# A change to a kernel

A Trainium2 kernel in Tile for eight cores. Each change is traced through the code before it is run; then its result is given, and at the end why.

## The inputs

From the reference program:

~~~python
D_MODEL = 1024
BATCH = 1
SEQ = 512
DEPTH = 1
FOX_HEADS = 8
FOX_HEAD_DIM = 64
FOX_WIDTH = FOX_HEADS * FOX_HEAD_DIM
FOX_Q_BLOCK = 128
MOBA_HEADS = 8
MOBA_HEAD_DIM = 64
MOBA_WIDTH = MOBA_HEADS * MOBA_HEAD_DIM
MOBA_BLOCK = 256
MOBA_TOPK = 3
MOBA_Q_CHUNK = 16
MLSTM_HEADS = 4
MLSTM_QK_DIM = 64
MLSTM_V_DIM = 128
MLSTM_QK_WIDTH = MLSTM_HEADS * MLSTM_QK_DIM
MLSTM_V_WIDTH = MLSTM_HEADS * MLSTM_V_DIM
MLSTM_CHUNK = 64
MLSTM_CONV = 4
N_BRANCHES = 3
BRANCH_WIDTH = 512
RMS_EPS = 1e-6
NEG = -1e30
SPLIT_SIZES = (
    FOX_WIDTH, FOX_WIDTH, FOX_WIDTH, FOX_WIDTH, FOX_HEADS,
    MOBA_WIDTH, MOBA_WIDTH, MOBA_WIDTH, MOBA_WIDTH,
    2 * MLSTM_QK_WIDTH, MLSTM_V_WIDTH, MLSTM_V_WIDTH, MLSTM_V_WIDTH,
    MLSTM_HEADS, MLSTM_HEADS,
    N_BRANCHES * D_MODEL,
)
IN_WIDTH = int(sum(SPLIT_SIZES))
SPLIT_POINTS = tuple(int(v) for v in np.cumsum(SPLIT_SIZES)[:-1])
kernel_name = "hybrid_fox_moba_mlstm_gated_parallel"
_drawn_inputs = setup_float32
def setup_float32(seed: int = 0) -> dict:
    key = jax.random.key(0)
    ks = jax.random.split(key, 12)
    f32 = jnp.float32
    x = jax.random.normal(ks[0], (BATCH, SEQ, D_MODEL), f32)
    norm_g = 1.0 + 0.02 * jax.random.normal(ks[1], (DEPTH, D_MODEL), f32)
    w_in = jax.random.normal(ks[2], (DEPTH, D_MODEL, IN_WIDTH), f32) * D_MODEL ** -0.5
    fox_b_f = (jnp.linspace(1.0, 4.0, FOX_HEADS, dtype=f32)[None, :]
               + 0.05 * jax.random.normal(ks[3], (DEPTH, FOX_HEADS), f32))
    mlstm_conv_w = jax.random.normal(ks[4], (DEPTH, MLSTM_CONV, 2 * MLSTM_QK_WIDTH), f32) * MLSTM_CONV ** -0.5
    mlstm_b_i = 0.1 * jax.random.normal(ks[5], (DEPTH, MLSTM_HEADS), f32)
    mlstm_b_f = (jnp.linspace(3.0, 6.0, MLSTM_HEADS, dtype=f32)[None, :]
                 + 0.05 * jax.random.normal(ks[6], (DEPTH, MLSTM_HEADS), f32))
    mlstm_head_g = 1.0 + 0.02 * jax.random.normal(ks[7], (DEPTH, MLSTM_V_WIDTH), f32)
    w_branch = jax.random.normal(ks[8], (DEPTH, N_BRANCHES, BRANCH_WIDTH, D_MODEL), f32) * BRANCH_WIDTH ** -0.5
    w_out = jax.random.normal(ks[9], (DEPTH, D_MODEL, D_MODEL), f32) * (0.5 * D_MODEL ** -0.5)
    final_norm_g = 1.0 + 0.02 * jax.random.normal(ks[10], (D_MODEL,), f32)
    return {"x": x, "norm_g": norm_g, "w_in": w_in, "fox_b_f": fox_b_f,
            "mlstm_conv_w": mlstm_conv_w, "mlstm_b_i": mlstm_b_i, "mlstm_b_f": mlstm_b_f,
            "mlstm_head_g": mlstm_head_g, "w_branch": w_branch, "w_out": w_out,
            "final_norm_g": final_norm_g}
def setup_float32(seed=0):
    import zlib
    import numpy as np
    out = dict(_drawn_inputs(seed))
    spreads = {}
    factors = {'norm_g': 7.118, 'mlstm_b_i': 8.0, 'mlstm_head_g': 8.0, 'final_norm_g': 2.92}
    for name, (base, spread) in spreads.items():
        noise = np.random.default_rng([zlib.crc32(name.encode()), seed]).standard_normal(out[name].shape)
        drawn = base * np.exp(spread * noise) if base else spread * noise
        out[name] = __import__('jax').numpy.asarray(drawn.astype(out[name].dtype))
    for name, factor in factors.items():
        out[name] = (out[name] * factor).astype(out[name].dtype)
    return out
def setup_inputs():
    return {k: jnp.asarray(v).astype(jnp.bfloat16) for k, v in setup_float32(0).items()}
~~~

## The kernel

This version passes the check below. Lines that stand in the diff are not repeated here, as marked.

~~~python
import numpy as np
import concourse.bass as bass
from concourse import mybir
from concourse.libnrt import PhysicalAddress, get_dma_mask_from_physical, logical_to_physical_core_id
ALU = mybir.AluOpType
AF = mybir.ActivationFunctionType
ET = mybir.EngineType
BF = mybir.dt.bfloat16
F32 = mybir.dt.float32
FH = mybir.dt.float16
AX = mybir.AxisListType
NEG = -1e30
GROUP = [list(range(8))]
OFF = dict(aq=0, ak=512, av=1024, az=1536, af=2048, bq=2056, bk=2568, bv=3080, bz=3592,
           cq=4104, ck=4360, cv=4616, co=5128, cz=5640, ci=6152, cf=6156, g=6160)
def input_shard_spec():
# ... lines 17 to 23 stand in the diff
        "mlstm_head_g": (None, e),
        "w_branch": (None, None, None, e),
    }
def _tables():
    rows = np.zeros((8, 512), np.float16)
    sel = np.zeros((8, 8), np.float32)
    k = np.arange(512, dtype=np.float32)
    for h in range(8):
        rows[h] = (2.0 ** -(h + 1.0)) * k
        sel[h, h // 2 * 2:h // 2 * 2 + 2] = 1.0
    return rows, sel
def kernel(tc, ins, outs):
    nc = tc.nc
    V, S, P, T, D = nc.vector, nc.scalar, nc.gpsimd, nc.tensor, nc.sync
    x = ins["x"][0]
    w = ins["w_in"][0]
    rows_np, sel_np = _tables()
    t_rows = nc.inline_tensor(rows_np, name="t_rows")
    t_sel = nc.inline_tensor(sel_np, name="t_sel")
    def after(inst, dep, sync=True):
        kind = mybir.DependencyClass.Sync if sync else mybir.DependencyClass.NoSync
        tc.add_manual_dep(inst.ins, dep.ins.name, mybir.DependencyInfo(kind, mybir.DependencyReason.DATA), reason="hold")
    with tc.sbuf_pool(name="sb", bufs=1) as pool, tc.psum_pool(name="ps", bufs=8) as pp, \
            tc.manual_schedule(engines={ET.PE, ET.Activation, ET.DVE, ET.SP}):
        def sb(shape, dt=BF, name=None):
            return pool.tile(shape, dt, name=name)
        def ps(shape=(128, 512), dt=F32):
            return pp.tile(list(shape), dt, name="ps", tag="ps")
        def allgather(out, src, stream):
            with tc.collective(replica_groups=GROUP, shared_outs=[out], sems=1, stream=stream) as cc:
                (recv,) = cc.sems
                send = cc.remote_dma_broadcast_einops(out, src, remote_sem=recv, repeat="R p f -> S p R f")
                cc.wait_inc(recv, send, acquire=[out])
            return send
        kF = sb([128, 512], FH, name="kF")
        qF = sb([128, 512], FH, name="qF")
        kM = sb([128, 512], FH, name="kM")
        qM = sb([128, 512], FH, name="qM")
        def gather(outs_, srcs, stream):
            with tc.collective(replica_groups=GROUP, shared_outs=outs_, sems=len(outs_), stream=stream) as cc:
                for arm in tc.SwitchCoreId([ET.Pool], n=128):
                    rank = arm.logical % 8
                    chip = arm.logical - rank
                    def addr(r):
                        return PhysicalAddress.from_phys(logical_to_physical_core_id(chip + r))
                    def route(r):
                        return get_dma_mask_from_physical(addr(r).phys, addr(0).phys)
                    to = addr(0)
                    for out, src, recv in zip(outs_, srcs, cc.sems):
                        cc.remote_dma(out[:, rank], src, remote_sem=recv, pid=to.pnc, routing_id=to.rid, dma_engine_mask=route(rank))
                    if rank == 0:
                        for out, recv in zip(outs_, cc.sems):
# ... lines 76 to 82 stand in the diff
        wv = sb([128, 8, 208], name="wv")
        S.preload_act_table_set("natural_log_exp_and_others")
        wrm = sb([128, 512], name="wrm")
        V.memset(wrm[:], 1.0)
        ones_f = sb([128, 128], F32, name="ones_f")
        V.memset(ones_f[:], 1.0)
        zero_f = sb([128, 128], F32, name="zero_f")
        V.memset(zero_f[:], 0.0)
        idf = sb([128, 128], F32, name="idf")
        tri = sb([128, 128], FH, name="tri")
        ones_h = sb([128, 128], FH, name="ones_h")
        V.memset(ones_h[:], 1.0)
        V.memset(kM[64:66, :], 0.0)
        V.memset(qM[64:66, :], 0.0)
        mask = sb([128, 128], name="mask")
        idb = sb([128, 128], name="idb")
        P.affine_select(idb[:], wrm[:, 0:128], [[1, 128]], ALU.is_equal, 0.0, base=0, channel_multiplier=-1)
        P.affine_select(idf[:], ones_f[:], [[1, 128]], ALU.is_equal, 0.0, base=0, channel_multiplier=-1)
        idh = sb([128, 128], FH, name="idh")
        P.affine_select(mask[:], zero_f[:], [[-1, 128]], ALU.is_ge, NEG, base=0, channel_multiplier=1)
        tri_i = P.affine_select(tri[:], ones_h[:], [[1, 128]], ALU.is_ge, 0.0, base=0, channel_multiplier=-1)
        brow = sb([128, 3], name="brow")
        for j, nm in enumerate(("fox_b_f", "mlstm_b_f", "mlstm_b_i")):
            after(P.dma_start(out=brow[:, j:j + 1], in_=ins[nm][:, :].broadcast_to([128, 1])), tri_i, False)
        ones_r = sb([1, 128], name="ones_r")
        mhalf = sb([128, 4], F32, name="mhalf")
        lnc = sb([128, 3], F32, name="lnc")
        def wload(dst, off, width):
            return D.dma_start(out=dst, in_=w[:, bass.ds(off, width)].rearrange("(k p) c -> p k c", p=128))
        wfl = sb([128, 16], name="wfl")
        wload(wv[:, :, 0:64], pid * 64 + OFF["av"], 64)
        fcols = w[bass.ds(pid * 128, 128), 1024:9232].rearrange("p (g c) -> p g c", g=2)[:, :, 1024:1032]
        D.dma_start(out=wfl[:].rearrange("p (g c) -> p g c", g=2), in_=fcols)
        for n, c in enumerate(("bv", "cv")):
            wload(wv[:, :, n * 64 + 64:n * 64 + 128], pid * 64 + OFF[c], 64)
        cw = sb([4, 128], name="cw")
        cwd = ins["mlstm_conv_w"][0]
        D.dma_start(out=cw[:].rearrange("t (g c) -> t g c", g=2), in_=cwd.rearrange("t (g c) -> t g c", g=2)[:, :, bass.ds(hp * 64, 64)])
        wc = sb([128, 8, 128], name="wc")
        w_hold = wload(wc[:, :, 0:64], hp * 64 + OFF["cq"], 64)
        wload(wc[:, :, 64:128], hp * 64 + OFF["ck"], 64)
        wq = sb([128, 8, 128], name="wq")
        wload(wq[:, :, 0:64], pid * 64 + OFF["aq"], 64)
        wload(wq[:, :, 64:128], pid * 64 + OFF["bq"], 64)
        wk = sb([128, 8, 128], name="wk")
        wload(wk[:, :, 0:64], pid * 64 + OFF["ak"], 64)
        wload(wk[:, :, 64:128], pid * 64 + OFF["bk"], 64)
        D.dma_start(out=kM[64:65, :], in_=t_rows[bass.ds(pid, 1), :])
        sel = sb([128, 8], F32, name="sel")
        D.dma_start(out=sel[:], in_=t_sel[bass.ds(pid, 1), :].broadcast_to([128, 8]))
        grow = sb([1, 64], name="grow")
        D.dma_start(out=grow[:], in_=ins["mlstm_head_g"][:, :])
        wz = sb([128, 8, 256], name="wz")
        for n, c in enumerate(("co", "az", "bz", "cz")):
            wload(wz[:, :, n * 64:(n + 1) * 64], pid * 64 + OFF[c], 64)
        wg = sb([128, 3, 8, 128], name="wg")
        for n in (2, 0, 1):
            wload(wg[:, n], pid * 128 + (OFF["g"] + n * 1024), 128)
        wbr = ins["w_branch"][0]
        wbc = sb([128, 8, 128], name="wbc")
        for h in range(2):
            D.dma_start(out=wbc[h * 64:(h + 1) * 64], in_=wbr[2].rearrange("(r p) d -> p r d", p=64))
        wba = sb([128, 8, 128], name="wba")
        for n in range(2):
            D.dma_start(out=wba[n * 64:(n + 1) * 64], in_=wbr[n].rearrange("(r p) d -> p r d", p=64))
        wo = sb([128, 8, 1024], name="wo")
        wor = ins["w_out"][0].rearrange("(r p) e -> p r e", p=128)
        for q in range(4):
            D.dma_start(out=wo[:, 2 * q:2 * q + 2], in_=wor[:, 2 * q:2 * q + 2])
# ... lines 152 to 158 stand in the diff
        va = sb([128, 4, 3, 65], name="va")
        warm = ps()
        for j in range(4):
            T.matmul(warm[:], wrm[:, 0:128], wrm[:], start=True, stop=True)
        gcol = sb([128, 8], F32, name="gcol")
        gcol_p = ps((128, 8), BF)
        ss1 = sb([64, 2], F32, name="ss1")
        jka = sb([64, 512], name="jka")
        jkb = sb([64, 512], name="jkb")
        x_p = ps((128, 8, 64), BF)
        T.transpose(gcol_p[:], gn8[:], idb[0:8, 0:8])
        for k in range(8):
            T.transpose(x_p[:, k], xs[:, k * 128:(k + 1) * 128], idb[0:64, 0:64])
        S.activation(jka[:], xs[:, 0:512], AF.Square, accum_out=ss1[:, 0:1])
        V.memset(lnc[:, 1:2], float(np.log(32.0)))
        V.tensor_tensor_reduce(jkb[:], xs[:, 512:1024], xs[:, 512:1024], 1.0, 1024e-6, ALU.mult, ALU.add, accum_out=ss1[:, 1:2])
        V.tensor_copy(gcol[:], gcol_p[:])
        ln1 = sb([64, 1], F32, name="ln1")
        rs1 = sb([64, 1], F32, name="rs1")
        S.activation(ln1[:], ss1[:, 0:1], AF.Ln, bias=ss1[:, 1:2])
        S.activation(rs1[:], ln1[:], AF.Exp, bias=lnc[0:64, 1:2], scale=-0.5)
        hT = [sb([128, 8, 4, 64], FH, name=f"hT{h}") for h in range(2)]
        colr = sb([64, 8, 1], F32, name="colr")
        allgather(wv[:, :, 192:208], wfl[:], "w")
        for h in range(2):
            hs = sb([128, 4, 64], FH, name=f"hs{h}")
            ev = V.tensor_tensor(hs[:], x_p[:, h * 4:h * 4 + 4], gcol[:, h * 4:h * 4 + 4].unsqueeze(2).broadcast_to([128, 4, 64]), ALU.mult)
            allgather(hT[h][:].rearrange("p r k t -> p r (k t)"), hs[:].rearrange("p k t -> p (k t)"), f"h{h}")
            if h == 0:
                allgather(colr[:], rs1[:], "r")
        V.tensor_copy(idh[:], idf[:])
        vpid = V.partition_id()
        vhp = V.snap(vpid // 2)
        idb2 = sb([128, 128], name="idb2")
        V.memset(ones_r[:], 1.0)
        V.memset(mhalf[:], -0.5)
        V.memset(lnc[:, 0:1], float(np.log(2.0)))
        V.memset(lnc[:, 2:3], 1024e-6)
        after(w_hold, ev)
        V.tensor_scalar(idb2[:], idf[:], 2.0, None, ALU.mult)
        V.memset(qF[64:66, :], 1.0)
        V.memset(qF[64:65, :], 64.0)
        V.memset(qM[64:65, :], 1.0)
        V.memset(cqs[:, 0:3], 0.0)
        V.memset(va[:, :, :, 64:65], 2.0)
        vall = [sb([64, 8, 256], name=f"vall{h}") for h in range(4)]
        pair4 = sb([128, 4, 32], F32, name="pair4")
        V.tensor_reduce(pair4[:, 0, :], idf[:].rearrange("p (q t) -> p t q", q=4), AX.X, ALU.add)
        for q in range(1, 4):
            V.tensor_copy(pair4[:, q, :], pair4[:, 0, :])
        def hk(k):
            return hS[k // 4][:, :, k % 4, :]
        def tok_mm(out, i, rhs, ks, stop):
            for k in ks:
                for e in range(2):
                    T.matmul(out[e * 64:(e + 1) * 64, :], hT[k // 4][:, 2 * i + e, k % 4, :], rhs[:, k, :], start=(k == 0),
                             stop=(stop and k == 7))
        warm2 = ps()
        for j in range(10):
            T.matmul(warm2[:], wrm[:, 0:128], wrm[:], start=True, stop=True)
        def v_mm(i, half):
            tok_mm(a_p[i], i, wv, range(half * 4, half * 4 + 4), True)
        def c_mm(q, wt, ks):
            for k in ks:
                T.matmul(q[:], wt[:, k, :], hk(k), start=(k == 0), stop=(k == 7))
        a_p = [ps((128, 208)) for i in range(4)]
        for i in range(4):
            v_mm(i, 0)
        dgr = sb([64, 8, 64], FH, name="dgr")
        V.tensor_tensor(dgr[:], idh[0:64, 0:64].unsqueeze(1).broadcast_to([64, 8, 64]), colr[:].broadcast_to([64, 8, 64]), ALU.mult)
        rcol = sb([128, 4], F32, name="rcol")
        rhalf = sb([128, 4], F32, name="rhalf")
        for z in range(2):
            V.tensor_copy(rcol[z * 64:(z + 1) * 64, :], colr[:].rearrange("p (i e) o -> p e (i o)", e=2)[:, z])
        r_p = ps((128, 8, 64))
        T.matmul(r_p[:], ones_h[0:64, :], dgr[:], start=True, stop=True)
        rrow = sb([128, 8, 64], FH, name="rrow")
        S.activation(rrow[:], r_p[:], AF.Copy)
        hS = [sb([128, 8, 4, 64], FH, name=f"hS{h}") for h in range(2)]
        for h in range(2):
            for z in range(2):
                (P if h and z else V).tensor_tensor(hS[h][:, :, 2 * z:2 * z + 2, :], hT[h][:, :, 2 * z:2 * z + 2, :],
                                                    rrow[:].unsqueeze(2).broadcast_to([128, 8, 2, 64]), ALU.mult)
        for i in range(4):
            v_mm(i, 1)
            S.activation(va[:, i, :, 0:64], a_p[i][:, 0:192].rearrange("p (n c) -> p n c", c=64), AF.Copy, scale=rcol[:, i:i + 1])
        V.tensor_scalar(rhalf[:], rcol[:], 0.5, None, ALU.mult)
        cq_p = ps()
        c_mm(cq_p, wc, range(4))
        cwc = sb([128, 4], F32, name="cwc")
        cw_p = ps((128, 4), BF)
        T.transpose(cw_p[:], cw[:], idb[0:4, 0:4])
        c_mm(cq_p, wc, range(4, 8))
        q_p = ps()
        c_mm(q_p, wq, range(4))
        fcol = sb([128, 3, 4], F32, name="fcol")
        f16 = sb([128, 16, 4], F32, name="f16")
        for i in range(4):
            V.tensor_scalar(f16[:, :, i], a_p[i][:, 192:208], rcol[:, i:i + 1], None, ALU.mult)
        for j, o in enumerate((vpid, vhp + 12, vhp + 8)):
            V.tensor_scalar(fcol[:, j:j + 1, :], f16[:, bass.ds(o, 1), :], brow[:, j:j + 1], None, ALU.add)
        fl = fcol[:, 0:2, :]
        nab = sb([128, 2, 4], F32, name="nab")
        V.scalar_tensor_tensor(nab[:], fl, -1.0, fl, ALU.mult, ALU.min)
        V.tensor_copy(cwc[:], cw_p[:])
        dg = sb([128, 4, 128], name="dg")
        for j in range(4):
            V.tensor_scalar(dg[:, j, :], idb[:], cwc[:, j:j + 1], None, ALU.mult)
        eab = sb([128, 2, 4], F32, name="eab")
        S.activation(eab[:], nab[:], AF.Exp)
        lab = sb([128, 2, 4], F32, name="lab")
        S.activation(lab[:], eab[:], AF.Ln, bias=1.0)
        lf = sb([128, 2, 4], F32, name="lf")
        V.scalar_tensor_tensor(lf[:], fl, 0.0, lab[:], ALU.min, ALU.subtract)
        lfh = sb([128, 2, 2, 4], FH, name="lfh")
        V.tensor_copy(lfh[:, 0], lf[:])
        V.tensor_tensor(lfh[:, 1], lf[:], lfh[:, 0], ALU.subtract)
        S.activation(cqs[:, 3:515], cq_p[:], AF.Copy)
        S.preload_act_table_set("exp_and_others")
        def proj(wt):
            q = ps()
            c_mm(q, wt, range(8))
            return q
        c_p = ps((128, 2, 4))
        for z in range(2):
            T.matmul(c_p[:], tri[:], lfh[:, z], start=(z == 0), stop=False)
            for j in range(1, 4):
                T.matmul(c_p[:, :, j:4], ones_h[:], lfh[:, z, :, 0:4 - j], start=False, stop=(z == 1 and j == 3))
        c_mm(q_p, wq, range(4, 8))
        C = sb([128, 2, 4], F32, name="C")
        V.tensor_copy(C[:], c_p[:])
        a_c = sb([128, 4], F32, name="a_c")
        V.tensor_tensor(a_c[:], fcol[:, 2, :], C[:, 1, :], ALU.subtract)
        ah = sb([128, 2, 4], FH, name="ah")
        V.tensor_copy(ah[:, 0], a_c[:])
        V.tensor_tensor(ah[:, 1], a_c[:], ah[:, 0], ALU.subtract)
        sp = sb([128, 4, 2], FH, name="sp")
        V.tensor_scalar(sp[:, :, 0], C[:, 0, :], -1.0 / 64, None, ALU.mult)
        hi64 = sb([128, 4], F32, name="hi64")
        V.tensor_scalar(hi64[:], sp[:, :, 0], 64.0, None, ALU.mult)
        V.scalar_tensor_tensor(sp[:, :, 1], C[:, 0, :], -1.0, hi64[:], ALU.mult, ALU.subtract)
        S.activation(qM[0:64, :], q_p[64:128, :], AF.Copy, scale=0.125)
        u_p = ps()
        for j in range(4):
            T.matmul(u_p[:], dg[:, j, :], cqs[:, j:j + 512], start=(j == 0), stop=(j == 3))
        ut = sb([128, 512], F32, name="ut")
        S.activation(ut[:], u_p[:], AF.Tanh, scale=0.5)
        V.tensor_scalar(qF[0:64, :], q_p[0:64, :], 0.125, None, ALU.mult)
        ab_p = ps()
        for j in range(4):
            for z in range(2):
                T.matmul(ab_p[:, j * 128:(j + 1) * 128], ah[:, z, j:j + 1].broadcast_to([128, 128]), idh[:], start=(z == 0),
                         stop=(z == 1))
        Mb = sb([128, 512], F32, name="Mb")
        V.tensor_tensor_scan(Mb[:], zero_f[:, 0:1].broadcast_to([128, 512]), ab_p[:], 0.0, ALU.add, ALU.max)
        sp_p = ps((2, 512))
        for j in range(4):
# ... lines 316 to 369 stand in the diff
            S.activation(thz[:, i, :], z_p[:], AF.Tanh, scale=rhalf[:, i:i + 1])
            S.activation(zc[:, i, :], z_p[:, 64:256], AF.Copy, scale=rcol[:, i:i + 1])
# ... lines 372 to 510 stand in the diff
                inc = cc.remote_dma_broadcast_einops(mr[:], mg[:].rearrange("p (s f) -> p s f", s=8), remote_sem=recv,
# ... lines 512 to 543 stand in the diff
            T.matmul(ss_p[:], pair4[:].rearrange("p q t -> p (q t)"), ss3[:], start=True, stop=True)
            ln3 = sb([128, 1], F32, name=f"ln3{h}")
            rs3 = sb([128, 1], F32, name=f"rs3{h}")
            S.activation(ln3[:], ss_p[:], AF.Ln, bias=lnc[:, 2:3])
            S.activation(rs3[:], ln3[:], AF.Exp, bias=lnc[:, 1:2], scale=-0.5)
            return rs3
        def out_scale(h, rs3):
# ... lines 551 to 563 stand in the diff
                for h in range(2):
                    for q in range(4):
                        (D if q % 2 == 0 else S).dma_start(out=ov[h][q], in_=vall[h * 2 + q // 2][q % 2 * 32:(q % 2 + 1) * 32])
~~~

## The check

Each version is built for the chip and then run in the instruction-level simulator with its race detector on. The run must end, and the outputs must be finite and agree with the reference within bounds. A version can fail by a data race, a semaphore race, a deadlock, NaN or inf, wrong values, a read of memory that it has not written, or a refusal by the build. The simulator fills memory that was never written with NaN and refuses most reads of bytes that still belong to an earlier tile. Tile gives a tile its slot at its first write; tiles of one tag take their slots in the order in which the code first writes them, while other ready work may be reordered; a deadlock over slots is found when the kernel is built.

## Change 1, to the kernel above

~~~diff
--- before.py
+++ after.py
@@ -17,7 +17,6 @@
     e = ("core_a", "core_b", "hbm")
     h = ("core_a", "core_b")
     return {
-        "x": (None, e, None),
         "fox_b_f": (None, e),
         "mlstm_b_i": (None, h),
         "mlstm_b_f": (None, h),
@@ -76,7 +75,9 @@
                             cc.wait_inc(recv, sum(route(r).bit_count() for r in range(8)), acquire=[out])
         xs = sb([64, 1024], name="xs")
         gn8 = sb([8, 128], name="gn8")
-        S.dma_start(out=xs[:], in_=x[:, :])
+        for arm in tc.SwitchCoreId([ET.Activation], n=128):
+            rank = arm.logical % 8
+            S.dma_start(out=xs[:], in_=x[rank * 64:(rank + 1) * 64, :])
         S.dma_start(out=gn8[:], in_=ins["norm_g"][0].rearrange("(k p) -> k p", p=128))
         pid = D.partition_id()
         hp = pid // 2
@@ -152,7 +153,8 @@
         xe = sb([128, 2, 256], name="xe")
         gfin = sb([128, 256], name="gfin")
         for q in range(4):
-            D.dma_start(out=xe[q * 32:(q + 1) * 32], in_=x[:, q * 256:(q + 1) * 256].rearrange("(h t) e -> t h e", h=2))
+            for h in range(2):
+                D.dma_start(out=xe[q * 32:(q + 1) * 32, h, :], in_=x[bass.ds(pid * 32 + h * 256, 32), q * 256:(q + 1) * 256])
             D.dma_start(out=gfin[q * 32:(q + 1) * 32],
                         in_=ins["final_norm_g"][q * 256:(q + 1) * 256].rearrange("(o e) -> o e", o=1).broadcast_to([32, 256]))
         cqs = sb([128, 515], name="cqs")
@@ -316,54 +318,59 @@
             T.matmul(sp_p[:, j * 128:(j + 1) * 128], sp[:, j, :], idh[:], start=True, stop=True)
         S.activation(kF[64:66, :], sp_p[:], AF.Copy)
         k_p = proj(wk)
-        Wm = [sb([128, 512 - j * 128], name=f"Wm{j}") for j in range(4)]
-        Mc = [sb([128, 128], F32, name=f"Mc{j}") for j in range(4)]
-        for j in range(4):
-            V.tensor_scalar(Mc[j][:], Mb[:, j * 128:(j + 1) * 128], a_c[:, j:j + 1], 0.0, ALU.subtract, ALU.max)
+        WmA = sb([128, 384], name="WmA")
+        WmB = sb([128, 896], name="WmB")
         qC = sb([64, 512], name="qC")
         kC = sb([64, 512], name="kC")
         V.scalar_tensor_tensor(qC[:], ut[0:64, :], 1.0, u_p[0:64, :], ALU.add, ALU.mult)
         V.scalar_tensor_tensor(kC[:], ut[64:128, :], 1.0, u_p[64:128, :], ALU.add, ALU.mult)
         Md = sb([128, 4, 128], F32, name="Md")
         mt = sb([128, 4], F32, name="mt")
+        Mm = [sb([128, 2, 128], F32, name=f"Mm{h}") for h in range(2)]
+        for h in range(2):
+            P.affine_select(Mm[h][:], Mb[:, h * 256:h * 256 + 256].rearrange("p (j t) -> p j t", j=2), [[0, 2], [1, 128]],
+                            ALU.is_ge, -NEG, base=0, channel_multiplier=-1)
+        def wm(t, c0, j, src):
+            S.activation(t[:, c0:c0 + src.shape[-1]], src, AF.Exp, bias=a_c[:, j:j + 1], scale=-1.0)
+        wm(WmA, 0, 0, Mm[0][:, 0])
+        wm(WmA, 128, 0, Mb[:, 128:256])
+        wm(WmA, 256, 1, Mm[0][:, 1])
         P.tensor_tensor(Md[:], Mb[:].rearrange("p (j t) -> p j t", j=4), idf[:].unsqueeze(1).broadcast_to([128, 4, 128]), ALU.mult)
         n = 64
         while n:
             P.tensor_tensor(Md[:, :, 0:n], Md[:, :, 0:n], Md[:, :, n:2 * n], ALU.add)
             n //= 2
         P.tensor_tensor(mt[:], Md[:, :, 0], C[:, 1, :], ALU.add)
-        for j in range(4):
-            S.activation(Wm[j][:, 0:128], Mc[j][:], AF.Exp, scale=-1.0)
-            P.affine_select(Wm[j][:, 0:128], Wm[j][:, 0:128], [[1, 128]], ALU.is_ge, 0.0, base=0, channel_multiplier=-1)
-            if j < 3:
-                S.activation(Wm[j][:, 128:], Mb[:, (j + 1) * 128:512], AF.Exp, bias=a_c[:, j:j + 1], scale=-1.0)
-            if j == 0:
-                S.activation(kM[0:64, :], k_p[64:128, :], AF.Copy)
+        S.activation(kM[0:64, :], k_p[64:128, :], AF.Copy)
         V.tensor_copy(kF[0:64, :], k_p[0:64, :])
+        negm = [sb([128, 4], F32, name=f"negm{n}") for n in range(2)]
         pE = [[sb([128, (i + 1) * 128], name=f"pE{n}{i}") for i in range(4)] for n in range(2)]
-        pT = [sb([128, 10, 128], name=f"pT{n}") for n in range(2)]
-        blk = (0, 1, 3, 6)
-        def score(n, qA, kA):
-            negm = sb([128, 4], F32, name=f"negm{n}")
-            for i in range(4):
-                s_p = ps((128, (i + 1) * 128))
-                T.matmul(s_p[:], qA[0:66, i * 128:(i + 1) * 128], kA[0:66, 0:(i + 1) * 128], start=True, stop=False)
-                T.matmul(s_p[:, i * 128:(i + 1) * 128], idb[:], mask[:], start=False, stop=True)
-                V.tensor_reduce(negm[:, i:i + 1], s_p[:], AX.X, ALU.max, negate=True)
-                S.activation(pE[n][i][:], s_p[:], AF.Exp, bias=negm[:, i:i + 1])
-        def turn(n, rows):
-            first, count = blk[rows[0]], sum(i + 1 for i in rows)
+        pT = [[sb([128, 3 + 4 * h, 128], name=f"pT{n}{h}") for h in range(2)] for n in range(2)]
+        qk = ((qF, kF), (qM, kM))
+        def score(n, i):
+            qA, kA = qk[n]
+            s_p = ps((128, (i + 1) * 128))
+            T.matmul(s_p[:], qA[0:66, i * 128:(i + 1) * 128], kA[0:66, 0:(i + 1) * 128], start=True, stop=False)
+            T.matmul(s_p[:, i * 128:(i + 1) * 128], idb[:], mask[:], start=False, stop=True)
+            V.tensor_reduce(negm[n][:, i:i + 1], s_p[:], AX.X, ALU.max, negate=True)
+            S.activation(pE[n][i][:], s_p[:], AF.Exp, bias=negm[n][:, i:i + 1])
+        def blk(h, i, j):
+            return (0, 1, 0, 3)[i] + j
+        def turn(n, h, eng):
+            count = 3 + 4 * h
             tp = ps((128, count, 128), BF)
-            for i in rows:
+            for i in (2 * h, 2 * h + 1):
                 for j in range(i + 1):
-                    T.transpose(tp[:, blk[i] - first + j, :], pE[n][i][:, j * 128:(j + 1) * 128], idb[:])
-            if count > 4:
-                S.activation(pT[n][:, first:first + count, :], tp[:], AF.Copy)
+                    T.transpose(tp[:, blk(h, i, j), :], pE[n][i][:, j * 128:(j + 1) * 128], idb[:])
+            if eng is S:
+                S.activation(pT[n][h][:], tp[:], AF.Copy)
             else:
-                V.tensor_copy(pT[n][:, first:first + count, :], tp[:])
+                V.tensor_copy(pT[n][h][:], tp[:])
         thz = sb([128, 4, 256], F32, name="thz")
         sz = sb([128, 4, 3, 64], name="sz")
         zc = sb([128, 4, 192], name="zc")
+        th1 = sb([128, 4, 64], F32, name="th1")
+        gb = sb([128, 64], name="gb")
         def zo(i):
             z_p = ps((128, 256))
             tok_mm(z_p, i, wz, range(8), True)
@@ -372,139 +379,176 @@
             szi = sz[:, i].rearrange("p n c -> p (n c)")
             P.tensor_tensor(szi, thz[:, i, 64:256], zc[:, i, :], ALU.mult)
             P.tensor_tensor(szi, szi, zc[:, i, :], ALU.add)
+            S.activation(th1[:, i], thz[:, i, 0:64], AF.Copy, bias=1.0)
+        def szg(h):
+            hs_ = slice(2 * h, 2 * h + 2)
+            P.tensor_tensor(sz[:, hs_, 2, :], sz[:, hs_, 2, :], gb[:].unsqueeze(1).broadcast_to([128, 2, 64]), ALU.mult)
+        GWA = sb([128, 384], name="GWA")
+        GWB = sb([128, 896], name="GWB")
+        em2 = sb([128, 4], F32, name="em2")
+        hc = [sb([128, 2, 64], F32, name=f"hc{h}") for h in range(2)]
+        ssa = [sb([128, 8, 2], F32, name=f"ssa{h}") for h in range(2)]
+        ssm = [sb([128, 2], F32, name=f"ssm{h}") for h in range(2)]
+        yab = [sb([128, 2, 2, 64], name=f"yab{h}") for h in range(2)]
+        yabT = [sb([128, 256], name=f"yabT{h}") for h in range(2)]
+        yab_all = [sb([128, 8, 256], name=f"yab_all{h}") for h in range(2)]
+        ycT = [sb([128, 128], name=f"ycT{h}") for h in range(2)]
+        yc_all = [sb([128, 8, 128], name=f"yc_all{h}") for h in range(2)]
+        gt = sb([128, 3, 2, 256], name="gt")
+        def qk_c(dst, wt, parts):
+            c0 = parts[0][3]
+            g_p = ps((128, sum(t1 - t0 for _, t0, t1, _ in parts)))
+            for j, t0, t1, c in parts:
+                T.matmul(g_p[:, c - c0:c - c0 + t1 - t0], kC[:, j * 128:(j + 1) * 128], qC[:, t0:t1], start=True, stop=True)
+            n = g_p.shape[-1]
+            V.scalar_tensor_tensor(dst[:, c0:c0 + n], g_p[:], 1.0 / 32, wt[:, c0:c0 + n], ALU.mult, ALU.mult)
+        def gw(j, i):
+            if i < 2:
+                return GWA[:, (j + i) * 128:(j + i + 1) * 128]
+            c = 768 if j == 3 else j * 256 + (i - 2) * 128
+            return GWB[:, c:c + 128]
+        def read_c(h):
+            o_p = ps((128, 2, 65))
+            for ii in range(2):
+                i = 2 * h + ii
+                for j in range(i + 1):
+                    T.matmul(o_p[:, ii, :], gw(j, i), va[:, j, 2, :], start=(j == 0), stop=(j == i))
+            return o_p
+        def norm_c(h, o_p):
+            dn = sb([128, 2], F32, name=f"dn{h}")
+            ss2 = sb([128, 2], F32, name=f"ss2{h}")
+            hsq = sb([128, 64], name=f"hsq{h}")
+            V.scalar_tensor_tensor(dn[:], o_p[:, :, 64], -1.0, em2[:, 2 * h:2 * h + 2], ALU.mult, ALU.max)
+            V.tensor_tensor(dn[:], o_p[:, :, 64], dn[:], ALU.max)
+            V.reciprocal(dn[:], dn[:])
+            for ii in range(2):
+                V.scalar_tensor_tensor(hc[h][:, ii], o_p[:, ii, 0:64], dn[:, ii:ii + 1], th1[:, 2 * h + ii], ALU.mult, ALU.mult)
+            for ii in range(2):
+                S.activation(hsq[:], hc[h][:, ii], AF.Square, accum_out=ss2[:, ii:ii + 1])
+            allgather(ssa[h][:], ss2[:], f"s{h}")
+        def pv(n, h):
+            oo = ps((128, 2, 65))
+            for ii in range(2):
+                i = 2 * h + ii
+                for j in range(i + 1):
+                    T.matmul(oo[:, ii, :], pT[n][h][:, blk(h, i, j), :], va[:, j, n, :], start=(j == 0), stop=(j == i))
+            return oo
+        def norm_ab(h, oo):
+            yn = sb([128, 2, 64], name=f"yn{h}")
+            rc = [sb([128, 2], F32, name=f"rc{h}{n}") for n in range(2)]
+            for n in (1, 0):
+                V.reciprocal(rc[n][:], oo[n][:, :, 64])
+            for ii in range(2):
+                S.activation(yn[:, ii], oo[1][:, ii, 0:64], AF.Copy, scale=rc[1][:, ii:ii + 1])
+            for ii in range(2):
+                V.scalar_tensor_tensor(yab[h][:, ii, 0, :], oo[0][:, ii, 0:64], rc[0][:, ii:ii + 1], sz[:, 2 * h + ii, 0, :], ALU.mult, ALU.mult)
+            V.tensor_tensor(yab[h][:, :, 1, :], yn[:], sz[:, 2 * h:2 * h + 2, 1, :], ALU.mult)
+        def send_ab(h):
+            yp = ps((128, 256), BF)
+            for ii in range(2):
+                T.transpose(yp[:, ii * 128:(ii + 1) * 128], yab[h][:, ii].rearrange("p n c -> p (n c)"), idb[:])
+            V.tensor_copy(yabT[h][:], yp[:])
+            allgather(yab_all[h][:], yabT[h][:], f"y{h}")
+        def stat_c(h):
+            ssx = sb([128, 2, 8], F32, name=f"ssx{h}")
+            V.tensor_tensor(ssx[:], ssa[h][:].rearrange("p r f -> p f r"), sel[:].unsqueeze(1).broadcast_to([128, 2, 8]), ALU.mult)
+            V.tensor_reduce(ssm[h][:], ssx[:], AX.X, ALU.add)
+            V.tensor_scalar(ssm[h][:], ssm[h][:], 4.0 / 128, 4e-6, ALU.mult, ALU.add)
+            P.tensor_tensor(ssm[h][:], ssm[h][:], mhalf[:, 0:2], ALU.pow)
+        def gate_c(h):
+            yc = sb([128, 2, 64], name=f"yc{h}")
+            for ii in range(2):
+                V.scalar_tensor_tensor(yc[:, ii], hc[h][:, ii], ssm[h][:, ii:ii + 1], sz[:, 2 * h + ii, 2, :], ALU.mult, ALU.mult)
+            return yc
+        def send_c(h, yc):
+            ycp = ps((128, 128), BF)
+            T.transpose(ycp[:], yc[:].rearrange("p i c -> p (i c)"), idb[:])
+            V.tensor_copy(ycT[h][:], ycp[:])
+            allgather(yc_all[h][:], ycT[h][:], f"yc{h}")
+        def gates(n, h):
+            gp = ps((128, 256))
+            for k in range(8):
+                T.matmul(gp[:], wg[:, n, k, :], hS[k // 4][:, 4 * h:4 * h + 4, k % 4, :], start=(k == 0), stop=(k == 7))
+            S.activation(gt[:, n, h, :], gp[:], AF.Tanh, scale=0.5)
         zo(0)
-        score(1, qM, kM)
-        score(0, qF, kF)
+        for i in range(2):
+            score(1, i)
+        for i in range(2):
+            score(0, i)
+        qk_c(GWA, WmA, ((0, 0, 256, 0), (1, 128, 256, 256)))
+        wm(WmB, 0, 0, Mb[:, 256:512])
+        wm(WmB, 256, 1, Mb[:, 256:512])
         zo(1)
-        GW = sb([128, 4, 512], name="GW")
-        for j in range(4):
-            g_p = ps((128, 512 - j * 128))
-            T.matmul(g_p[:], kC[:, j * 128:(j + 1) * 128], qC[:, j * 128:512], start=True, stop=True)
-            V.scalar_tensor_tensor(GW[:, j, j * 128:512], g_p[:], 1.0 / 32, Wm[j][:], ALU.mult, ALU.mult)
-        for rows in ((0, 1, 2), (3,)):
-            turn(1, rows)
-        em2 = sb([128, 4], F32, name="em2")
+        wm(WmB, 512, 2, Mm[1][:, 0])
+        wm(WmB, 640, 2, Mb[:, 384:512])
+        wm(WmB, 768, 3, Mm[1][:, 1])
         S.activation(em2[:], mt[:], AF.Exp, bias=lnc[:, 0:1], scale=-1.0)
-        th1 = sb([128, 4, 64], F32, name="th1")
-        gb = sb([128, 64], name="gb")
+        score(1, 2)
+        score(1, 3)
+        turn(1, 0, S)
+        score(0, 2)
+        turn(0, 0, S)
+        score(0, 3)
         gr_p = ps((128, 64))
         T.matmul(gr_p[:], ones_r[:], grow[:], start=True, stop=True)
+        zo(2)
         S.activation(gb[:], gr_p[:], AF.Copy)
-        zo(2)
-        S.activation(th1[:, 0:3], thz[:, 0:3, 0:64], AF.Copy, bias=1.0)
+        szg(0)
+        oo = [None, None]
+        for n in (1, 0):
+            oo[n] = pv(n, 0)
+        o_p = read_c(0)
+        norm_c(0, o_p)
+        norm_ab(0, oo)
+        qk_c(GWB, WmB, ((0, 256, 512, 0), (1, 256, 512, 256)))
+        qk_c(GWB, WmB, ((2, 256, 512, 512), (3, 384, 512, 768)))
         zo(3)
-        S.activation(th1[:, 3], thz[:, 3, 0:64], AF.Copy, bias=1.0)
-        o_p = ps((128, 4, 65))
-        for i in range(4):
-            for j in range(i + 1):
-                T.matmul(o_p[:, i, :], GW[:, j, i * 128:(i + 1) * 128], va[:, j, 2, :], start=(j == 0), stop=(j == i))
-        P.tensor_tensor(sz[:, :, 2, :], sz[:, :, 2, :], gb[:].unsqueeze(1).broadcast_to([128, 4, 64]), ALU.mult)
-        dn = sb([128, 4], F32, name="dn")
-        V.scalar_tensor_tensor(dn[:], o_p[:, :, 64], -1.0, em2[:], ALU.mult, ALU.max)
-        V.tensor_tensor(dn[:], o_p[:, :, 64], dn[:], ALU.max)
-        V.reciprocal(dn[:], dn[:])
-        hc = sb([128, 4, 64], F32, name="hc")
-        ss2 = sb([128, 4], F32, name="ss2")
-        hsq = sb([128, 64], name="hsq")
-        for i in range(4):
-            V.scalar_tensor_tensor(hc[:, i], o_p[:, i, 0:64], dn[:, i:i + 1], th1[:, i], ALU.mult, ALU.mult)
-        for rows in ((0, 1, 2), (3,)):
-            turn(0, rows)
-        for i in range(4):
-            S.activation(hsq[:], hc[:, i], AF.Square, accum_out=ss2[:, i:i + 1])
-        ssa = sb([128, 8, 4], F32, name="ssa")
-        allgather(ssa[:], ss2[:], "s")
-        gt = sb([128, 3, 2, 8, 32], name="gt")
-        gp = {}
-        def gates_a(n):
-            gp[n] = ps()
-            for k in range(4):
-                T.matmul(gp[n][:], wg[:, n, k, :], hk(k), start=(k == 0), stop=False)
-        def gates_b(n):
-            for k in range(4, 8):
-                T.matmul(gp[n][:], wg[:, n, k, :], hk(k), start=False, stop=(k == 7))
-            S.activation(gt[:, n], gp[n][:].rearrange("p (b h t) -> p h b t", h=2, t=32), AF.Tanh, scale=0.5)
-        yab = sb([128, 4, 2, 64], name="yab")
-        yabT = [sb([128, 256], name=f"yabT{h}") for h in range(2)]
-        yab_all = [sb([128, 8, 256], name=f"yab_all{h}") for h in range(2)]
-        yc = sb([128, 2, 2, 64], name="yc")
-        ycT = sb([128, 256], name="ycT")
-        yc_all = sb([128, 8, 256], name="yc_all")
-        def pv(n):
-            oo = ps((128, 4, 65))
-            for i in range(4):
-                for j in range(i + 1):
-                    T.matmul(oo[:, i, :], pT[n][:, blk[i] + j, :], va[:, j, n, :], start=(j == 0), stop=(j == i))
-            rc = sb([128, 4], F32, name=f"rc{n}")
-            V.reciprocal(rc[:], oo[:, :, 64])
-            if n:
-                yn = sb([128, 4, 64], name="yn")
-                for i in range(4):
-                    S.activation(yn[:, i], oo[:, i, 0:64], AF.Copy, scale=rc[:, i:i + 1])
-                return yn
-            for i in range(4):
-                V.scalar_tensor_tensor(yab[:, i, n, :], oo[:, i, 0:64], rc[:, i:i + 1], sz[:, i, n, :], ALU.mult, ALU.mult)
-        gates_a(2)
-        yn = pv(1)
-        pv(0)
-        gates_b(2)
-        V.tensor_tensor(yab[:, :, 1, :], yn[:], sz[:, :, 1, :], ALU.mult)
-        gates_a(0)
-        ssm = sb([128, 4], F32, name="ssm")
-        ssx = sb([128, 4, 8], F32, name="ssx")
-        V.tensor_tensor(ssx[:], ssa[:].rearrange("p r f -> p f r"), sel[:].unsqueeze(1).broadcast_to([128, 4, 8]), ALU.mult)
-        V.tensor_reduce(ssm[:], ssx[:], AX.X, ALU.add)
-        V.tensor_scalar(ssm[:], ssm[:], 4.0 / 128, 4e-6, ALU.mult, ALU.add)
-        P.tensor_tensor(ssm[:], ssm[:], mhalf[:], ALU.pow)
-        yp = ps((128, 512), BF)
-        for i in range(4):
-            T.transpose(yp[:, i * 128:(i + 1) * 128], yab[:, i].rearrange("p n c -> p (n c)"), idb[:])
-        def send_yab(h):
-            V.tensor_copy(yabT[h][:].rearrange("p (b t) -> p b t", t=32), yp[:].rearrange("p (b h t) -> p h b t", h=2, t=32)[:, h])
-            allgather(yab_all[h][:], yabT[h][:], f"y{h}")
-        send_yab(0)
-        send_yab(1)
-        for i in range(4):
-            V.scalar_tensor_tensor(yc[:, i % 2, i // 2, :], hc[:, i], ssm[:, i:i + 1], sz[:, i, 2, :], ALU.mult, ALU.mult)
-        gates_b(0)
-        gates_a(1)
-        ycp = ps((128, 256), BF)
-        for ii in range(2):
-            T.transpose(ycp[:, ii * 128:(ii + 1) * 128], yc[:, ii].rearrange("p q c -> p (q c)"), idb[:])
-        V.tensor_copy(ycT[:].rearrange("p (h b t) -> p h b t", h=2, t=32), ycp[:].rearrange("p (b h t) -> p h b t", h=2, t=32))
-        allgather(yc_all[:], ycT[:], "yc")
-        gates_b(1)
-        S.preload_act_table_set("natural_log_exp_and_others")
+        szg(1)
+        send_ab(0)
+        turn(1, 1, S)
+        turn(0, 1, V)
+        stat_c(0)
+        gates(2, 0)
+        for n in (1, 0):
+            oo[n] = pv(n, 1)
+        o_p = read_c(1)
+        norm_c(1, o_p)
+        norm_ab(1, oo)
+        yc0 = gate_c(0)
+        gates(0, 0)
+        send_c(0, yc0)
+        send_ab(1)
+        stat_c(1)
+        gates(1, 0)
+        yc1 = gate_c(1)
+        gates(2, 1)
+        send_c(1, yc1)
         mrec = {}
-        def branch_ab(h, mc=None):
-            bb = [ps((128, 256)) for n in range(2)]
+        def branch_ab(h, z):
+            bb = [ps((128, 128)) for n in range(2)]
             for r in range(8):
                 for n in range(2):
                     hs_ = slice(n * 64, (n + 1) * 64)
-                    T.matmul(bb[n][:], wba[hs_, r, :], yab_all[h][hs_, r, :], start=(r == 0), stop=(r == 7))
-            tt = [sb([128, 256], F32, name=f"tt{h}{n}") for n in range(2)]
+                    T.matmul(bb[n][:], wba[hs_, r, :], yab_all[h][hs_, r, z * 128:(z + 1) * 128], start=(r == 0), stop=(r == 7))
+            tt = [sb([128, 128], F32, name=f"tt{h}{z}{n}") for n in range(2)]
             for n in range(2):
-                V.scalar_tensor_tensor(tt[n][:], gt[:, n, h].rearrange("p b t -> p (b t)"), 1.0, bb[n][:], ALU.add, ALU.mult)
-            if mc is not None:
-                V.tensor_tensor(mc[:], mc[:], tt[0][:].rearrange("p (q t) -> p q t", q=2), ALU.add)
-            if mc is not None:
-                return tt[1]
-            P.tensor_tensor(tt[0][:], tt[0][:], tt[1][:], ALU.add)
+                V.scalar_tensor_tensor(tt[n][:], gt[:, n, h, z * 128:(z + 1) * 128], 1.0, bb[n][:], ALU.add, ALU.mult)
+            V.tensor_tensor(tt[0][:], tt[0][:], tt[1][:], ALU.add)
             return tt[0]
         def branch_c(h):
             bc = [ps((128, 128)) for q in range(2)]
             for r in range(8):
                 for q in range(2):
                     hs_ = slice(q * 64, (q + 1) * 64)
-                    T.matmul(bc[q][:], wbc[hs_, r, :], yc_all[hs_, r, h * 128:(h + 1) * 128], start=(r == 0), stop=(r == 7))
+                    T.matmul(bc[q][:], wbc[hs_, r, :], yc_all[h][hs_, r, :], start=(r == 0), stop=(r == 7))
             mc = sb([128, 2, 128], F32, name=f"mc{h}")
             for q in range(2):
-                V.scalar_tensor_tensor(mc[:, q, :], gt[:, 2, h, q * 4:(q + 1) * 4, :].rearrange("p b t -> p (b t)"), 1.0,
-                                       bc[q][:], ALU.add, ALU.mult)
+                V.scalar_tensor_tensor(mc[:, q, :], gt[:, 2, h, q * 128:(q + 1) * 128], 1.0, bc[q][:], ALU.add, ALU.mult)
             return mc
-        def merge(h, tsum, mc):
+        def merge(h, ts, mc):
             mg = sb([128, 256], name=f"mg{h}")
-            V.tensor_tensor(mg[:], tsum[:], mc[:].rearrange("p q t -> p (q t)"), ALU.add)
+            for z in range(2):
+                V.tensor_tensor(mg[:, z * 128:(z + 1) * 128], ts[z][:], mc[:, z, :], ALU.add)
             mr = sb([128, 8, 32], name=f"mrec{h}")
             with tc.collective(replica_groups=GROUP, shared_outs=[mr[:]], sems=1, stream=f"m{h}") as cc:
                 (recv,) = cc.sems
@@ -512,32 +556,29 @@
                                                      rearrange="R P S F -> S P R F")
                 cc.wait_inc(recv, inc, acquire=[mr[:]])
             mrec[h] = mr
-        ts0 = branch_ab(0)
-        ts1 = branch_ab(1)
-        mc0 = branch_c(0)
-        merge(0, ts0, mc0)
-        mc1 = branch_c(1)
-        merge(1, ts1, mc1)
-        warm3 = ps()
-        for j in range(3):
-            T.matmul(warm3[:], wrm[:, 0:128], wrm[:], start=True, stop=True)
-        ov = outs[0][0].rearrange("(r h t) (q e) -> h q t r e", h=2, t=32, q=4)
+        def branches(h):
+            ts = [branch_ab(h, z) for z in range(2)]
+            merge(h, ts, branch_c(h))
+        branches(0)
+        gates(0, 1)
+        gates(1, 1)
+        S.preload_act_table_set("natural_log_exp_and_others")
+        branches(1)
+        ov = outs[0][0].rearrange("(h r t) (q e) -> h q t r e", h=2, t=32, q=4)
         fos = [ps((128, 256)) for h in range(2)]
         for h in range(2):
             T.matmul(fos[h][:], idb2[:], xe[:, h, :], start=True, stop=False)
-        def out_mm(h, rs):
-            fo = fos[h]
-            for r in rs:
+        def out_mm(h):
+            for r in range(8):
                 for q in range(4):
-                    T.matmul(fo[q * 32:(q + 1) * 32, :], mrec[h][:, r, :], wo[:, r, q * 256:(q + 1) * 256], start=False,
+                    T.matmul(fos[h][q * 32:(q + 1) * 32, :], mrec[h][:, r, :], wo[:, r, q * 256:(q + 1) * 256], start=False,
                              stop=(r == 7), tile_position=(0, q * 32))
-            return fo
         vg = [sb([128, 256], name=f"vg{h}") for h in range(2)]
-        def out_res(h, fo):
+        def out_res(h):
             vsq = sb([128, 256], name=f"vsq{h}")
             ss3 = sb([128, 1], F32, name=f"ss3{h}")
-            S.activation(vsq[:], fo[:], AF.Square, scale=0.5, accum_out=ss3[:])
-            V.scalar_tensor_tensor(vg[h][:], fo[:], 0.5, gfin[:], ALU.mult, ALU.mult)
+            S.activation(vsq[:], fos[h][:], AF.Square, scale=0.5, accum_out=ss3[:])
+            V.scalar_tensor_tensor(vg[h][:], fos[h][:], 0.5, gfin[:], ALU.mult, ALU.mult)
             return ss3
         def out_norm(h, ss3):
             ss_p = ps((128, 1))
@@ -551,13 +592,15 @@
             vo = sb([128, 256], name=f"vo{h}")
             V.tensor_scalar(vo[:], vg[h][:], rs3[:], None, ALU.mult)
             gather([vall[h * 2 + c][:] for c in range(2)], [vo[c * 64:(c + 1) * 64] for c in range(2)], f"v{h}")
-        fo0 = out_mm(0, range(8))
-        s0 = out_res(0, fo0)
-        fo1 = out_mm(1, range(5))
+        out_mm(0)
+        s0 = out_res(0)
+        warm3 = ps()
+        for j in range(3):
+            T.matmul(warm3[:], wrm[:, 0:128], wrm[:], start=True, stop=True)
         r0 = out_norm(0, s0)
-        out_mm(1, range(5, 8))
         out_scale(0, r0)
-        s1 = out_res(1, fo1)
+        out_mm(1)
+        s1 = out_res(1)
         out_scale(1, out_norm(1, s1))
         for arm in tc.SwitchCoreId([ET.SP, ET.Activation], n=128):
             if arm.logical % 8 == 0:
~~~

### Trace

1. Hunks in order.
   - The shard spec loses `"x"`.
   - `xs` is loaded inside a `SwitchCoreId` on Activation, from rows `rank * 64`.
   - `xe` is loaded by eight DMAs from rows `pid * 32 + h * 256`.
   - `Wm`, `Mc` and the in-place selects become `WmA`, `WmB` and two `Mm` tiles. `pT` is split by half, and `score` and `turn` take one row block or one half.
   - `GW` becomes `GWA` and `GWB`. Readout, norms, gathers, gates, branches and merge run per half, with streams `s0`, `s1`, `yc0`, `yc1` in place of `s`, `yc`.
   - `ov` becomes `"(h r t)"`. `out_mm(1)` is no longer split, and `warm3` moves between the halves.

2. `xs`: does each core get its 64 tokens? Before, the whole local `x` filled a `[64, 1024]` tile. With the shard entry gone, `ins["x"][0]` should be `[512, 1024]`; how an absent name is treated is not printed, though `x[bass.ds(pid * 32 + h * 256, 32), ...]` needs it whole. Rank 0 loads rows 0:64, rank 3 rows 192:256, rank 7 rows 448:512. `hT[h]` is `p r k t`, so rank r's tokens must be r*64 onward, and they are. Each of the 128 arms holds exactly one DMA. The transposes and the Square that read `xs` come after the switch, so Tile must order them behind whichever arm runs. No arm leaves `xs` unwritten.

3. Is `pid` the same numbering as `rank`? The base takes the head from `pid`, stores the gathered result at slot R, and pairs slot r with rows r of `w_branch`; it stores results in `vall` at `out[:, rank]`. Its residual came from the shard, the merged tokens from destination S. These agree in a passing kernel only if the numberings coincide, so the two new row formulas are consistent.

4. Token layout at the end. `mg[h]` holds the 256 tokens of half h in order, and `(s f)` with f=32 sends tokens `h*256 + s*32 + t` to core s. `xe` loads `pid*32 + h*256 + t`: core 0 has 0:32 and 256:288, core 7 has 224:256 and 480:512. `ov` addresses `h*256 + r*32 + t`. All three match. Each `xe` DMA writes `[32, 256]` from `[32, 256]`; q and h together cover all 128 partitions and both halves before the `idb2` matmul reads `xe`.

5. Decay weights. `Mm[h]` keeps Mb where `t - p >= 0` and otherwise holds 1e30. `wm` forms exp(a - M), so a masked element is exp of about -1e30. The ScalarE page gives -Inf→0 and a saturation cubic for exp, whose far-negative range tends to 0; no NaN source appears. The dropped clamp at 0 matters only where M falls below a; M is a running maximum of a split into two fp16 parts, so for `t >= s` the excess is rounding only. Closed for the diagonal.

6. Columns. `WmA`: j=0 at 0 (t 0:128) and 128 (t 128:256), j=1 at 256. `qk_c(GWA, ...)` puts j=0, t 0:256 at 0, and j=1, t 128:256 at 256: equal. `WmB`: j=0 at 0, j=1 at 256, j=2 at 512 and 640, j=3 at 768. The two `GWB` calls produce 512 columns from 0 and 384 from 512. `gw(0,0)`=0, `gw(1,1)`=256, `gw(1,3)`=384, `gw(2,3)`=640, `gw(3,3)`=768. All agree, and each is written before `read_c`: `WmB` is filled before the `GWB` calls.

7. PSUM sizes. The largest `g_p` is 512 fp32, 2048 bytes. `turn(n,1)` takes 7*128 bf16, 1792 bytes. `blk(1,2,j)` gives 0..2 and `blk(1,3,j)` 3..6; `blk(0,0,0)`=0, `blk(0,1,j)`=1,2. Each fits one bank.

8. Do several `start=True` groups in one bank destroy sums? The Trainium skill's PSUM page says that `first_mm` clears bits over the bank but not data. In `qk_c` every group is a single matmul. In `read_c` and `pv`, ii=0 finishes all its j before ii=1 starts, and no later matmul adds to ii=0. Nothing open is cut.

9. Can eight slots deadlock? Around the first readout, `oo[1]`, `oo[0]` and `o_p` live together; `norm_c` and `norm_ab` read them before the `GWB` tiles, so at most three plus the next. Branches hold two `bb`, then two more, then two `bc`; each pair is read by its products before the next half. The tail has two `fos`, `warm3` and `ss_p`. In these parts code-order occupancy stays far below eight, and every reader stands before the next group on its own queue.

10. Cross-engine cycles. `norm_c(0)` needs `th1[:, 0:2]` from `zo(0)`, `zo(1)`, and `em2` from `mt`, which Pool computes from Mb, `idf` and C only. `szg(0)` needs `gb`, written just before; `szg(1)` follows `zo(3)`. `stat_c(0)` waits for `s0`, whose source on every core depends on nothing received later. `gate_c(0)` follows `stat_c(0)`, and `send_c` follows `gate_c`. No back edge appears.

11. Bank conflicts. In `norm_ab` both reciprocals precede on DVE; ACT reads `oo[1]` after `rc[1]`, while DVE then reads `oo[0]`, another bank. In `branch_ab` the operands on partitions 0:64 and 64:128 are different row tiles, but `bb[0]` and `bb[1]` are separate tiles, hence separate banks; likewise `bc`. VectorE products take one PSUM tensor each.

12. Halves in the branches. `gates(n, h)` takes ranks 4h:4h+4, so 256 tokens in order. `yabT[h]` column ii*128+t is token h*256+ii*128+t, and z selects the same block in `yab_all` and `gt`. `yc` transposed as `(i c)` puts block q on partitions q*64, which `branch_c` reads with `wbc`, duplicated in both halves. `mc[:, z, :]` and `ts[z]` are the same tokens.

13. Statistics. `ssa[h]` is `[128, 8, 2]`, `ssx` `[128, 2, 8]`; `mhalf[:, 0:2]` matches `ssm[h]`. The send is two fp32 per partition; `colr` already sends one. Scale constants are unchanged. Gather destinations have their own names at `bufs=1`, so no earlier tile shares their bytes.

14. Tables. `gates(0, 1)` and `gates(1, 1)` still use Tanh before the `natural_log_exp_and_others` preload; afterwards only Square, Ln and Exp run. Which set holds Square is not stated in full, but the tail used it before. `Wm` + `Mc` + `GW` shrink to smaller tiles, so space does not grow. The two extra streams are a resource whose limit no printed line gives.

15. Finding. No wrong index, unwritten read or unordered pair was found. The riskiest new access is `xs` written inside the core switch; it closes by one complete load per arm before the first transpose, with the builder's join of arms the remaining uncertainty. The token permutation closes by `"(h r t)"` against `pid * 32 + h * 256`. The forecast is a pass.

Verdict before the run: it passes the check (chance of passing: 80 in 100).

### Result

The version passed the check.

## Why change 1 passed

A near version produced NaN or inf:

~~~text
concourse.bass_interp.WorkerFailure: Worker process crashed during simulation: 1 (exit code 1), 2 (exit code 1), 3 (exit code 1), 4 (exit code 1), 5 (exit code 1), 7 (exit code 1), 8 (exit code 1)
Worker 1 raised bass_rust.NonfiniteError: dt.float32@Mb_593_set:[[512, 128], [1, 256]]_acted has 2653 nonfinite elements, 8.0963134765625%
(The other workers' errors are in this exception's `raised`, and on stderr.)
~~~

From that version to this one:

~~~diff
--- before.py
+++ after.py
@@ -327,10 +327,13 @@
         Md = sb([128, 4, 128], F32, name="Md")
         mt = sb([128, 4], F32, name="mt")
-        def wm(t, c0, j, t0, t1, diag):
-            S.activation(t[:, c0:c0 + t1 - t0], Mb[:, t0:t1], AF.Exp, bias=a_c[:, j:j + 1], scale=-1.0)
-            if diag:
-                P.affine_select(t[:, c0:c0 + 128], t[:, c0:c0 + 128], [[1, 128]], ALU.is_ge, 0.0, base=0, channel_multiplier=-1)
-        wm(WmA, 0, 0, 0, 256, True)
-        wm(WmA, 256, 1, 128, 256, True)
+        Mm = [sb([128, 2, 128], F32, name=f"Mm{h}") for h in range(2)]
+        for h in range(2):
+            P.affine_select(Mm[h][:], Mb[:, h * 256:h * 256 + 256].rearrange("p (j t) -> p j t", j=2), [[0, 2], [1, 128]],
+                            ALU.is_ge, -NEG, base=0, channel_multiplier=-1)
+        def wm(t, c0, j, src):
+            S.activation(t[:, c0:c0 + src.shape[-1]], src, AF.Exp, bias=a_c[:, j:j + 1], scale=-1.0)
+        wm(WmA, 0, 0, Mm[0][:, 0])
+        wm(WmA, 128, 0, Mb[:, 128:256])
+        wm(WmA, 256, 1, Mm[0][:, 1])
         P.tensor_tensor(Md[:], Mb[:].rearrange("p (j t) -> p j t", j=4), idf[:].unsqueeze(1).broadcast_to([128, 4, 128]), ALU.mult)
         n = 64
@@ -474,9 +477,10 @@
             score(0, i)
         qk_c(GWA, WmA, ((0, 0, 256, 0), (1, 128, 256, 256)))
-        wm(WmB, 0, 0, 256, 512, False)
-        wm(WmB, 256, 1, 256, 512, False)
+        wm(WmB, 0, 0, Mb[:, 256:512])
+        wm(WmB, 256, 1, Mb[:, 256:512])
         zo(1)
-        wm(WmB, 512, 2, 256, 512, True)
-        wm(WmB, 768, 3, 384, 512, True)
+        wm(WmB, 512, 2, Mm[1][:, 0])
+        wm(WmB, 640, 2, Mb[:, 384:512])
+        wm(WmB, 768, 3, Mm[1][:, 1])
         S.activation(em2[:], mt[:], AF.Exp, bias=lnc[:, 0:1], scale=-1.0)
         score(1, 2)
~~~

The easiest place to break was the diagonal decay weight exp(a − M), where a masked row can have a far above the running maximum M. `Mm[h]` is filled by `P.affine_select(Mm[h][:], Mb[...], ..., ALU.is_ge, -NEG, ...)`, so every masked element is 1e30 before the Exp, and `wm(WmA, 0, 0, Mm[0][:, 0])` then yields 0. Unmasked elements have t ≥ s, where M is at least a up to fp16-pair rounding.

The near version ran `S.activation(t[...], Mb[:, t0:t1], AF.Exp, bias=a_c[...], scale=-1.0)` over the diagonal block unmasked and selected afterwards. The message reports 2653 nonfinite elements, 8.0963134765625% (of 32768), for `Mb_593_set:[[512, 128], [1, 256]]_acted`: an activation over 128 partitions and 256 columns of `Mb`. The message prints no start column, so this can be the first `wm` call, columns 0 to 256, or `wm(WmB, 512, 2, 256, 512, True)`. Both cover a diagonal block. The two other calls of that width, with `False`, read the same columns in the version that passed. The Exp result itself overflowed; the later select to 0.0 came too late for the simulator's check.

The rule comes from the message: a nonfinite activation result stops the run even where a later select would overwrite it. The kernel before the change was protected by `V.tensor_scalar(Mc[j][:], ..., ALU.subtract, ALU.max)`, which clamped M − a at 0 before Exp.

On a chip. No chip run of this version is shown, and a pass in the simulator leaves that open.

The trace in hindsight. The forecast was right. Step 5 decided it: it saw that masked elements become 1e30 before Exp and that the removed clamp matters only where M is below a. It did not say that without the select those elements could overflow in the Exp.

Step 15 is not false, but it ranked `xs` as the riskiest new access, while the near version failed in the Exp over the diagonal. One sentence of step 9 is too strong: "every reader stands before the next group on its own queue". `gr_p` is read by the `gb` copy only after the activations of `zo(2)`, and `fos[1]` is read only after the reader of the first `ss_p`. The conclusion of step 9 stands, since the version built and ran.

The other recounts hold: 32·8 = 256 tokens per half, 7·128 bf16 = 1792 bytes, `GWB` 512 + 384 = 896 columns. The pass settles, for the simulator, the doubts left in steps 2, 14 and 15: the absent shard name, the extra streams and the join of the arms. Steps 2, 14 and 15 leaned on builder behaviour not printed.

To carry over. When a change drops a clamp ahead of an Exp, check that masked elements are made safe before the activation and not by a select after it, since the simulator rejects a nonfinite result at the activation.
